# A change to a kernel

A Trainium2 kernel in raw Bass. Each change is traced through the code before it is run; then its result is given, and at the end why.

## The inputs

From the reference program:

~~~python
D_MODEL = 1024
BATCH = 1
SEQ = 512
DEPTH = 2
GRID_W = 64
Q_BLOCK = 128
N_BRANCHES = 4
BRANCH_WIDTH = 256
A_Q_HEADS = 4
A_KV_HEADS = 2
A_HEAD_DIM = 64
ROPE_THETA = 10000.0
SSM_HEADS = 4
SSM_HEAD_DIM = 64
SSM_GROUPS = 2
SSM_STATE = 128
SSM_CONV = 5
SSM_CHUNK = 128
DIFF_HEADS = 4
DIFF_QK_DIM = 32
DIFF_V_DIM = 64
REL_BUCKETS = 32
REL_MAX_DIST = 128
SGU_GROUPS = 4
SGU_GROUP_DIM = 64
SGU_CHUNK = 128
N_EXPERTS = 16
EC_CAPACITY = 2
D_FF_EXPERT = 1024
PLE_DIM = 256
EPS = 1e-6
IN_SIZES = (
    A_Q_HEADS * A_HEAD_DIM, A_KV_HEADS * A_HEAD_DIM, A_KV_HEADS * A_HEAD_DIM,
    SSM_HEADS * SSM_HEAD_DIM, SSM_HEADS * SSM_HEAD_DIM,
    SSM_GROUPS * SSM_STATE, SSM_GROUPS * SSM_STATE, SSM_HEADS, SSM_HEADS,
    DIFF_HEADS * 2 * DIFF_QK_DIM, DIFF_HEADS * 2 * DIFF_QK_DIM, DIFF_HEADS * DIFF_V_DIM,
    2 * SGU_GROUPS * SGU_GROUP_DIM,
)
IN_WIDTH = sum(IN_SIZES)
CONV_CH = SSM_HEADS * SSM_HEAD_DIM + 2 * SSM_GROUPS * SSM_STATE
HEAD_DIM = 64
BLOCK = 128
def setup_inputs(seed=0):
    out = dict(first_inputs(seed))
    for name, value in second_inputs(seed + 1).items():
        if name != "x":
            out[name + "_2"] = value
    return out
def setup_inputs(seed=0):
    import zlib
    import numpy as np
    out = dict(_drawn_inputs(seed))
    spreads = {}
    factors = {'g_qnorm': 8.0,
     'g_knorm': 8.0,
     'd_skip': 3.976,
     'g_sgu': 2.807,
     'b_spatial': 2.767,
     'g_ple': 4.825,
     'norm_g_2': 8.0,
     'b_ada_2': 6.608,
     'sinks_2': 64.0,
     'w_br_a_2': 2.898,
     'w_br_b_2': 2.775}
    for name, (base, spread) in spreads.items():
        noise = np.random.default_rng([zlib.crc32(name.encode()), seed]).standard_normal(out[name].shape)
        drawn = base * np.exp(spread * noise) if base else spread * noise
        out[name] = __import__('jax').numpy.asarray(drawn.astype(out[name].dtype))
    for name, factor in factors.items():
        out[name] = (out[name] * factor).astype(out[name].dtype)
    return out
~~~

## The kernel

This version passes the check below. Parts that the changes do not touch are left out, as marked.

~~~python
from contextlib import ExitStack
import math
import numpy as np
import concourse.bass as bass
from concourse import mybir
F32 = mybir.dt.float32
F32R = mybir.dt.float32r
ACT = mybir.ActivationFunctionType
ALU = mybir.AluOpType
AX_X = mybir.AxisListType.X
P = 128
S = 512
NT = S // P
D = 1024
KD = D // P
# ... lines 16 to 28 left out
SIGNALS = [
    "inputs_loaded", "stored", "vector_step", "scalar_step",
    "squares_ready", "var_ready", "root_ready", "rstd_ready", "scaled_by_vector", "scaled_by_scalar",
    "turned", "turned_taken_scalar",
# ... lines 33 to 36 left out
    "hi_ready", "lo_ready", "landed_0", "landed_1", "side_landed",
# ... lines 38 to 60 left out
def mixer_kernel(nc, a, out):
    with ExitStack() as ctx:
# ... lines 63 to 66 left out
        X = sb("residual", [P, NT, D])
# ... lines 68 to 80 left out
        Zr = sb("projected", [P, NT * IN1])
        merged = Zr[:, 0:4096].rearrange("p (c n) -> p c n", c=KD)
        merged_lo = nc.alloc_sbuf_tensor_at("merged_lo", [P, KD, S], F32R, offset=projected_at)
        merged_hi = nc.alloc_sbuf_tensor_at("merged_hi", [P, KD, S], F32R, offset=projected_at + 4 * 4096)
        merged2 = Zr[:, 6144:10240].rearrange("p (c n) -> p c n", c=KD)
# ... lines 86 to 90 left out
        T = sb("work", [P, 6144])
# ... lines 92 to 96 left out
        PS = ctx.enter_context(nc.psum_tensor("ps", [P, 8, 512], F32))
        ident, ones = consts[:, 0:P], consts[:, P:2 * P]
# ... lines 99 to 106 left out
        p_T = T[:, 4096:5120].rearrange("p (k n) -> p k n", k=2)
        ple_side = T[:, 5120:6144].rearrange("p (k n) -> p k n", k=2)
        def ple_side_w(l, c):
            return a["w_ple"][l, :, c * 512:(c + 1) * 512].rearrange("(k p) n -> p k n", p=P)
        U = Zr[:, 0:NT * D].rearrange("p (t d) -> p t d", t=NT)
        bias_tiles = R[:, 4096:4096 + 4 * 896].rearrange("p (h c) -> p h c", h=4)
        skew = nc.dram_tensor("skew_scratch", (4, P * 1025), F32, kind="Internal").ap()
        bias_rows = nc.dram_tensor("bias_scratch", (4, 1024), F32, kind="Internal").ap()
        x_saved = nc.dram_tensor("residual_scratch", (S, D), F32, kind="Internal").ap()
        gate_saved = nc.dram_tensor("gate_scratch", (DEPTH, D), F32, kind="Internal").ap()
        modulation_saved = nc.dram_tensor("modulation_scratch", (DEPTH, P, 16), F32, kind="Internal").ap()
        def z_view(width):
            return Zr[:, 0:NT * width].rearrange("p (t d) -> p t d", t=NT)
        def load_constants():
            s = signals.stage()
            onehot, rel = T[0:32, 0:1024], small[0:32, 0:4]
            rows = T[0:4, 2048:3072].rearrange("p (b n) -> p b n", b=2)
            with nc.Block() as block:
                @block.sync
                def _(e):
                    e.dma_start(rel, a["rel_bias"]).then_inc(s["inputs_loaded"], 16)
                    e.dma_start(onehot, a["c_onehot"]).then_inc(s["inputs_loaded"], 16)
                    e.dma_start(X[:, :, :], a["x"][0, :, :].rearrange("(t p) d -> p t d", p=P)).then_inc(s["landed_0"], 16)
                    e.dma_start(consts[:, :], a["c_mats"]).then_inc(s["landed_0"], 16)
                    e.wait_ge(s["stage_b"], 2)
                    e.dma_start(bias_rows.rearrange("h (b n) -> h b n", b=2), rows).then_inc(s["stored"], 16)
                    e.wait_ge(s["stored"], 16)
                    e.wait_ge(s["landed_0"], 32)
                @block.tensor
                def _(e):
                    e.wait_ge(s["inputs_loaded"], 32)
                    for c in range(2):
                        e.matmul(PS[0:4, c, :], rel, onehot[:, c * 512:(c + 1) * 512], start=True, stop=True).then_inc(s["stage_c"], 1)
                @block.scalar
                def _(e):
                    for c in range(2):
                        e.wait_ge(s["stage_c"], c + 1)
                        e.activation(rows[:, c, :], PS[0:4, c, :], ACT.Copy).then_inc(s["stage_b"], 1)
        def turn_tensor(e, s, jobs, free):
            for j, srcs in enumerate(jobs):
                if j >= 4:
                    e.wait_ge(s[free], j - 3)
                for t, src in enumerate(srcs):
                    n = src.shape[-1]
                    ins = e.transpose(PS[0:n, j % 4, t * P:(t + 1) * P], src, ident)
                ins.then_inc(s["turned"], 1)
        turned = T[:, 1024:3072].rearrange("p (b n) -> p b n", b=4)
        def turn_to_float32(e, s, n, scale_col=None, bias_col=None):
            for j in range(n):
                e.wait_ge(s["turned"], j + 1)
                if j >= 4:
                    e.wait_ge(s["lo_ready"], j - 3)
                dst, src = turned[:, j % 4, :], PS[:, j % 4, :]
                if scale_col is None:
                    ins = e.activation(dst, src, ACT.Copy)
                elif bias_col is None:
                    ins = e.activation(dst, src, ACT.Copy, scale=scale_col[:, j:j + 1])
                else:
                    ins = e.activation(dst, src, ACT.Identity, scale=scale_col[:, j:j + 1], bias=bias_col[:, j:j + 1])
                ins.then_inc(s["turned_taken_scalar"], 1)
        def scaled_hi(e, s, n, scale_col):
            for j in range(n):
                e.wait_ge(s["turned"], j + 1)
                e.activation(T_hi[:, j, :], PS[:, j % 4, :], ACT.Copy, scale=scale_col[:, j:j + 1]).then_inc(s["turned_taken_scalar"], 1)
        def scaled_lo(e, s, n, scale_col):
            for j in range(n):
                e.wait_ge(s["turned_taken_scalar"], j + 1)
                e.scalar_tensor_tensor(T_lo[:, j, :], PS[:, j % 4, :], scale_col[:, j:j + 1], T_hi[:, j, :].bitcast(F32), ALU.mult, ALU.subtract).then_inc(s["lo_ready"], 1)
        def split_turned(e, s, n):
            for j in range(n):
                e.wait_ge(s["turned_taken_scalar"], j + 1)
                e.tensor_copy(T_hi[:, j, :], turned[:, j % 4, :]).then_inc(s["hi_ready"], 1)
                e.wait_ge(s["hi_ready"], j + 1)
                e.tensor_tensor(T_lo[:, j, :], turned[:, j % 4, :], T_hi[:, j, :].bitcast(F32), ALU.subtract).then_inc(s["lo_ready"], 1)
        def exact_products(e, dst, t, slot, kh, width, halves=2):
            w_hi = W_hi[:, slot, 0:4 * width].rearrange("p (k n) -> p k n", k=4)
            w_lo = W_lo[:, slot, 0:4 * width].rearrange("p (k n) -> p k n", k=4)
            for k in range(4):
                for m, (x, w) in enumerate(((T_hi, w_hi), (T_hi, w_lo), (T_lo, w_hi))):
                    ins = e.matmul(dst, x[:, 4 * kh + k, t * P:(t + 1) * P], w[:, k, :],
                                   start=kh == 0 and k == 0 and m == 0, stop=kh == halves - 1 and k == 3 and m == 2)
            return ins
        def norm_stage(loads, scale_col, bias_col=None, experts_of=None, save=False, slabs=None, ple=None):
# ... lines 190 to 195 stand in the diff
                    signals.zero_other(e)
                    if experts_of is not None or slabs is not None:
                        e.sem_clear(range(slot_loaded[0].num, slot_loaded[-1].num + 1))
                    for dst, src in loads:
                        e.dma_start(dst, src).then_inc(s["inputs_loaded"], 16)
                    if save:
                        e.dma_start(x_saved.rearrange("(t p) d -> p t d", p=P), X[:, :, :]).then_inc(s["stored"], 16)
                    if slabs is not None:
                        for q in range(3):
                            e.dma_start(ring_land[:, q, :], slabs(q)).then_inc(slot_loaded[q] if q else s["slab_landed_0"], 16)
                    if experts_of is not None:
                        for v in range(6):
                            load_expert_weights(e, experts_of, 0, v)
                    if loads:
                        e.wait_ge(s["inputs_loaded"], 16 * len(loads))
                    if save:
                        e.wait_ge(s["stored"], 16)
                @block.scalar
                def _(e):
                    st = Tally()
                    e.activation(root, ident[:, 0:4], ACT.Sqrt).then_inc(s["scalar_step"], st.add("scalar_step"))
                    for t in range(2):
                        e.wait_ge(s[st.name], st.value)
                        e.activation(junk, X[:, t, :], ACT.Square, accum_out=ssq[:, t:t + 1]).then_inc(s["scalar_step"], st.add("scalar_step"))
                    e.wait_ge(s[st.name], st.value)
# ... lines 221 to 229 stand in the diff
                        e.wait_ge(slot_loaded[0], EXPERT_LOADS + 16)
                        e.activation(W_hi[:, 0, :], landing[:, 0, :], ACT.Copy).then_inc(s["slab_hi"], 1)
                    if bias_col is None:
                        scaled_hi(e, s, KD, scale_col)
                    else:
                        turn_to_float32(e, s, KD, scale_col, bias_col)
                    if slabs is not None:
                        e.wait_ge(s["slab_landed_0"], 16)
                        e.activation(ring_hi[:, 0, :], ring_land[:, 0, :], ACT.Copy).then_inc(s["slab_hi"], 1)
                @block.vector
                def _(e):
                    st = Tally()
                    for t in range(2, NT):
                        if t > 2:
                            e.wait_ge(s[st.name], st.value)
                        e.tensor_tensor_reduce(squares, X[:, t, :], X[:, t, :], 1.0, 0.0, ALU.mult, ALU.add, ssq[:, t:t + 1]).then_inc(s["vector_step"], st.add("vector_step"))
                    e.wait_ge(s[st.name], st.value)
                    e.wait_ge(s["squares_ready"], 1)
                    e.tensor_scalar(var, ssq, 1.0 / D, EPS, ALU.mult, ALU.add).then_inc(s["var_ready"], 1)
# ... lines 249 to 256 stand in the diff
                        split_turned(e, s, KD)
                    if ple is not None:
                        e.wait_ge(s["slab_hi"], 1)
                        e.tensor_tensor(W_lo[:, 0, :], landing[:, 0, :], W_hi[:, 0, :].bitcast(F32), ALU.subtract).then_inc(s["slab_lo"], 1)
                    if slabs is not None:
                        e.wait_ge(s["slab_hi"], 1)
                        e.tensor_tensor(ring_lo[:, 0, :], ring_land[:, 0, :], ring_hi[:, 0, :].bitcast(F32), ALU.subtract).then_inc(s["slab_lo"], 1)
                @block.tensor
                def _(e):
                    if ple is not None:
                        e.wait_ge(slot_loaded[2], EXPERT_LOADS + 32)
# ... lines 268 to 276 stand in the diff
        def split_lo(e, s, kh, width):
            n = 4 * width
            e.tensor_tensor(W_lo[:, kh, 0:n], landing[:, kh, 0:n], W_hi[:, kh, 0:n].bitcast(F32), ALU.subtract).then_inc(s["lo_ready"], 1)
        def land(e, s, kh, src, width):
            e.dma_start(landing[:, kh, 0:4 * width].rearrange("p (k n) -> p k n", k=4), src.rearrange("(k p) n -> p k n", p=P)).then_inc(s[f"landed_{kh}"], 16)
        def rope_tile(e, s, st, step, x, heads, parts, table, t, tmp_a, tmp_b):
            n = 64 // parts // 2
            cos, sin = table[:, 0, t, :], table[:, 1, t, :]
            ta = tmp_a.rearrange("p (h d) -> p h d", h=heads)
            xv = x.rearrange("p h (a b n) -> p h a b n", a=parts, b=2)
            tv = tmp_b.rearrange("p (h a b n) -> p h a b n", h=heads, a=parts, b=2)
            sv = sin.rearrange("p (a b n) -> p a b n", a=parts, b=2)
            e.tensor_tensor(ta, x, cos.unsqueeze(1).to_broadcast([P, heads, 64]), ALU.mult).then_inc(s[step], st.add(step))
            for b in range(2):
                e.tensor_tensor(tv[:, :, :, b, :], xv[:, :, :, 1 - b, :], sv[:, :, b, :].unsqueeze(1).to_broadcast([P, heads, parts, n]), ALU.mult).then_inc(s[step], st.add(step))
            e.wait_ge(s[st.name], st.value)
            e.tensor_tensor(x, ta, tmp_b.rearrange("p (h d) -> p h d", h=heads), ALU.add).then_inc(s[step], st.add(step))
        x_pad = R[:, 0:6 * 516].rearrange("p (c n) -> p c n", c=6)
        xc = R[:, 4096:7168].rearrange("p (c n) -> p c n", c=6)
        dt_land = R[:, 7168:7232]
        dt_hi = nc.alloc_sbuf_tensor_at("dt_hi", [P, KD, 8], F32R, offset=branches_at + 4 * 7232)
        dt_lo = nc.alloc_sbuf_tensor_at("dt_lo", [P, KD, 8], F32R, offset=branches_at + 4 * 7296)
        FRONT_SLABS = 11
        def front_stage(l):
            s = signals.stage()
            Z = z_view(IN1)
            decay = X[:, :, :].rearrange("p t d -> p (t d)").rearrange("p (d t h n) -> p d t h n", d=2, t=NT, h=4)
            xw = R[:, 0:2048].rearrange("p (d t n) -> p d t n", d=2, t=NT)
            prev = R[:, 2048:4096].rearrange("p (d t n) -> p d t n", d=2, t=NT)
            th = T[:, 0:1024].rearrange("p (b n) -> p b n", b=2)
            Y = T[:, 0:1024].rearrange("p (t n) -> p t n", t=NT)
            spread = T[:, 1024:3072].rearrange("p (b h n) -> p b h n", b=4, h=4)
            zs = T[:, 1024:2048].rearrange("p (t n) -> p t n", t=NT)
            off = T[:, 2048:3072].rearrange("p (b n) -> p b n", b=4)
            ssm_row, dskip, gain = T[:, 3072:3332], T[:, 3072:3076], T[:, 3076:3332]
            junk, tmp = T[:, 3332:3588], T[:, 3588:3844]
            tok = T[:, 4096:6144].rearrange("p (t n) -> p t n", t=NT)
            dt_T = Z[0:8, 0, Z_XBC:Z_XBC + 512]
            dt_taken = s["relu_used"]
            cwb = small[:, 0:36]
            cw = cwb.rearrange("p (c k) -> p c k", c=6)
            dt_row, dtb, alog, ea = small[:, 40:56], small[:, 40:48], small[:, 48:56], small[:, 56:64]
            dtx = small[:, 64:96].rearrange("p (t c) -> p t c", t=NT)
            sp = small[:, 96:128].rearrange("p (t c) -> p t c", t=NT)
            dta = small[:, 160:192].rearrange("p (t c) -> p t c", t=NT)
            delta = small[:, 512:544].rearrange("p (t c) -> p t c", t=NT)
            acs = small[:, 544:576].rearrange("p (d t h) -> p d t h", d=2, t=NT)
            r_last = small[:, 576:608].rearrange("p (d t h) -> p d t h", d=2, t=NT)
            to_end = small[:, 608:640].rearrange("p (d t h) -> p d t h", d=2, t=NT)
            ssq, var, root, rstd = (small[:, 8 * i + 328:8 * i + 332] for i in range(4))
            Xf = X[:, :, :].rearrange("p t d -> p (t d)")
            places = [R[:, D * n:D * (n + 1)] for n in range(6)] + [Xf[:, D * n:D * (n + 1)] for n in range(4)]
            c_row, c_tanh = T[:, 4096:5120], T[:, 5120:6144]
            ada, b_ada, g_ada = small[:, 352:376], small[:, 376:400], small[:, 400:408]
            ada_landed = [s["landed_0"], s["landed_1"]]
            ada_groups = [(g, range(5 * g, min(5 * g + 5, 24))) for g in range(5)]
            landed = [s["slab_landed_0"], s["slab_landed_1"], s["slab_landed_2"]]
            pairs = [(d, t) for d in range(2) for t in range(NT)]
            state_bank = (6, 7, 4, 5)
            def by_channel(q):
                return q < 3 or q >= 9
            def first_step(q):
                return 2 * q if q < 3 else 6 + 4 * (q - 3) if q < 9 else 30 + 2 * (q - 9)
            def last_step(q):
                return first_step(q) + (1 if by_channel(q) else 3)
            def tile_of(q, n):
                return 2 * q + n if q < 3 else 6 + 4 * ((q - 3) // 2) + n if q < 9 else 18 + 2 * (q - 9) + n
            def step_of_tile(o):
                return o if o < 6 else 10 + 8 * ((o - 6) // 4) + (o - 6) % 4 if o < 18 else o + 12
            def h4(ap):
                return ap.rearrange("p (h n) -> p h n", h=4)
            def spread_h(ap):
                return ap.unsqueeze(2).to_broadcast([P, 4, 64])
            with nc.Block() as block:
                @block.sync
                def _(e):
                    signals.zero_other(e)
                    e.dma_start(cwb, a["conv_wb"][l, :, :]).then_inc(s["inputs_loaded"], 16)
                    e.dma_start(dt_row, a["dt_row"][l, :].partition_broadcast(P)).then_inc(s["inputs_loaded"], 16)
                    e.dma_start(ssm_row, a["ssm_row"][l, :].partition_broadcast(P)).then_inc(s["inputs_loaded"], 16)
# ... lines 357 to 391 left out
                def _(e):
# ... lines 393 to 414 left out
                    def steps_of_dt():
                        e.wait_ge(s["lo_ready"], 1)
# ... lines 417 to 420 left out
                    def turn_dt():
                        e.wait_ge(dt_taken, 1)
                        for t in range(NT):
                            ins = e.transpose(PS[:, 6, t * 8:(t + 1) * 8], dt_T[:, t * P:(t + 1) * P], ident[0:8, 0:8])
# ... lines 425 to 434 left out
                    def turn_tokens(t):
                        e.wait_ge(s["xc_ready"], 4)
                        e.wait_ge(s["stage_f"], 8)
                        for c in range(4):
                            ins = e.transpose(PS[:, 4 + t, c * P:(c + 1) * P], xc[:, c, t * P:(t + 1) * P], ident)
                        ins.then_inc(s["turned"], 1)
                    def gram(t):
                        if t < 2:
                            e.wait_ge(s["xc_ready"], 6)
                            e.wait_ge(s["turned_taken_scalar"], t + 1)
# ... lines 445 to 449 left out
                    def states(t):
                        e.wait_ge(s["scaled_by_vector"], t + 1)
                        e.wait_ge(s["turned_taken_scalar"], 4)
# ... lines 453 to 527 left out
                def _(e):
                    st = Tally()
                    def to_hi(q):
# ... lines 531 to 534 left out
                        e.activation(ring_hi[:, q % 3, :], ring_land[:, q % 3, :], ACT.Copy).then_inc(s["slab_hi"], 1)
                    def evict(o):
# ... lines 537 to 539 left out
                        if o < 6:
                            e.activation(x_pad[:, o, 2:514], src, ACT.Copy).then_inc(s["dense_scalar"], 1)
                        elif o < 10:
                            e.activation(Z[:, t, Z_Z:Z_Z + 256], src[:, 0:256], ACT.Copy, scale=0.5)
                            e.activation(Z[:, t, C_V:C_V + 256], src[:, 256:512], ACT.Copy).then_inc(s["dense_scalar"], 1)
                        elif o < 14:
                            e.activation(Z[:, t, A_QK:A_QK + 512], src, ACT.Copy).then_inc(s["dense_scalar"], 1)
                        elif o < 18:
                            e.activation(Z[:, t, D_UV:D_UV + 512], src, ACT.Copy).then_inc(s["dense_scalar"], 1)
                        else:
                            e.activation(Z[:, o - 18, C_Q:C_Q + 512], src, ACT.Copy).then_inc(s["dense_scalar"], 1)
# ... lines 551 to 560 left out
                    def take_tokens(t):
                        e.wait_ge(s["turned"], t + 1)
                        e.activation(tok[:, t, :], PS[:, 4 + t, :], ACT.Copy).then_inc(s["turned_taken_scalar"], 1)
# ... lines 564 to 568 left out
                    e.activation(dt_hi[:, :, :], dt_land.rearrange("p (k n) -> p k n", k=KD), ACT.Copy).then_inc(s["hi_ready"], 1)
# ... lines 570 to 574 left out
                    e.activation(dt_T, PS[0:8, 7, :], ACT.Copy).then_inc(dt_taken, 1)
# ... lines 576 to 579 left out
                    e.activation(sp, sp, ACT.Exp, scale=-1.0).then_inc(s["scalar_step"], st.add("scalar_step"))
# ... lines 581 to 630 left out
                    e.activation(c_tanh, c_row, ACT.Tanh, scale=0.5).then_inc(s["exp_done"], 1)
# ... lines 632 to 634 left out
                def _(e):
# ... lines 636 to 646 left out
                    for t in range(NT):
                        e.wait_ge(s["turned_taken_scalar"], t + 1)
                        e.tensor_tensor(h4(Y[:, t, :]), h4(tok[:, t, 0:256]), spread_h(dskip), ALU.mult).then_inc(s["pool_ready"], 1)
                @block.vector
                def _(e):
# ... lines 652 to 691 left out
                    def scale_to_end(t):
# ... lines 693 to 696 left out
                        ins.then_inc(s["scaled_by_vector"], 1)
# ... lines 698 to 735 left out
                    e.tensor_tensor(dt_lo[:, :, :], dt_land.rearrange("p (k n) -> p k n", k=KD), dt_hi[:, :, :].bitcast(F32), ALU.subtract).then_inc(s["lo_ready"], 1)
# ... lines 737 to 782 left out
                    for t in range(NT):
                        e.wait_ge(s["turned_taken_scalar"], t + 1)
# ... lines 785 to 802 left out
                    inner(e.reciprocal(rstd, root))
                    after_inner()
                    for t in range(NT):
                        inner(e.scalar_tensor_tensor(Z[:, t, Z_XBC:Z_XBC + 256], Y[:, t, :], rstd[:, t:t + 1], gain, ALU.mult, ALU.mult))
# ... lines 807 to 820 left out
        def embedding_stage(l):
            s = signals.stage()
            sg = T[:, 0:2048].rearrange("p (b n) -> p b n", b=4)
            tmp = T[:, 2048:4096].rearrange("p (b n) -> p b n", b=4)
            with nc.Block() as block:
                @block.sync
                def _(e):
                    signals.zero_other(e)
                    for kh in range(2):
                        if kh:
                            e.wait_ge(s["lo_ready"], 1)
# ... lines 832 to 835 left out
                def _(e):
                    for q in range(2):
                        for kh in range(2):
                            if q or kh:
                                e.wait_ge(s["lo_ready"], 2 * q + kh)
# ... lines 841 to 869 left out
                def _(e):
# ... lines 871 to 874 left out
                    def add(q):
                        for t in range(NT):
                            d = X[:, t, q * 512:(q + 1) * 512]
# ... lines 878 to 889 left out
        chosen = T[:, 3072:3584].rearrange("p (t n) -> p t n", t=NT)
# ... lines 891 to 893 left out
        router_w = T[:, 4096:4224].rearrange("p (k n) -> p k n", k=KD)
        halves = [W[:, 2048 * n:2048 * (n + 1)] for n in range(6)] + [R[:, 2048 * n:2048 * (n + 1)] for n in range(3)]
        halves += [Zr[:, 2048 * n:2048 * (n + 1)] for n in range(2, 5)] + [spare[:, 2048 * n:2048 * (n + 1)] for n in range(4)]
# ... lines 897 to 909 left out
        def route_stage(l):
            s = signals.stage()
            wr, aff = router_w, affinity
            aff_T, left, mask, ones_row, rank = (T[0:N_EXP, 512 * i + 512:512 * i + 1024] for i in range(5))
            top = T[0:N_EXP, 256:264]
            scores_T = T[0:N_EXP, 3072:3584]
# ... lines 916 to 918 left out
            with nc.Block() as block:
# ... lines 920 to 926 left out
                def _(e):
                    e.wait_ge(s["lo_ready"], 1)
# ... lines 929 to 933 left out
                    for t in range(NT):
                        ins = e.transpose(PS[:, 0, t * N_EXP:(t + 1) * N_EXP], scores_T[:, t * P:(t + 1) * P], ident[0:N_EXP, 0:N_EXP])
                    ins.then_inc(s["stage_a"], 1)
                    e.wait_ge(s["stage_c"], 1)
                    for t in range(NT):
                        ins = e.transpose(PS[0:N_EXP, 1, t * P:(t + 1) * P], aff[:, t, :], ident)
                    ins.then_inc(s["stage_d"], 1)
                    e.wait_ge(s["stage_f"], 1)
                    for t in range(NT):
                        ins = e.transpose(PS[:, 2, t * N_EXP:(t + 1) * N_EXP], rank[:, t * P:(t + 1) * P], ident[0:N_EXP, 0:N_EXP])
                    ins.then_inc(s["stage_g"], 1)
                @block.scalar
                def _(e):
                    e.wait_ge(s["product_ready"], 1)
                    e.activation(scores_T, PS[0:N_EXP, 3, :], ACT.Copy).then_inc(s["product_taken"], 1)
# ... lines 949 to 951 left out
                    e.activation(aff_T, PS[0:N_EXP, 1, :], ACT.Copy).then_inc(s["stage_e"], 1)
# ... lines 953 to 956 left out
                def _(e):
# ... lines 958 to 960 left out
                    e.tensor_tensor(router_lo[:, :, :], wr, router_hi[:, :, :].bitcast(F32), ALU.subtract).then_inc(s["lo_ready"], 1)
# ... lines 962 to 993 left out
        def expert_stage(l, gain_col):
            s = signals.stage()
            xe = Zr[:, 10240:11264].rearrange("p (k n) -> p k n", k=KD)
            sig, hid, hid_T = (T[:, 1024 * i:1024 * i + 1024] for i in range(3))
# ... lines 998 to 1000 left out
            with nc.Block() as block:
# ... lines 1002 to 1018 left out
                def _(e):
                    def gather(i):
                        for k in range(KD):
                            for t in range(NT):
                                ins = e.matmul(PS[:, 6 + k // 4, (k % 4) * P:(k % 4 + 1) * P], U[:, t, k * P:(k + 1) * P],
# ... lines 1024 to 1026 left out
                    def pair(i2, par, last):
                        i = i2 * 2 + par
                        for t in range(NT):
                            e.transpose(PS[:, 4, t * P:(t + 1) * P], chosen[:, t, :], ident)
# ... lines 1031 to 1049 left out
                        for k in range(KD):
                            ins = e.transpose(PS[:, 6 + k // 4, (k % 4) * P:(k % 4 + 1) * P], hid[:, k * P:(k + 1) * P], ident)
# ... lines 1052 to 1062 left out
                        e.wait_ge(s["lo_ready"], i + 1)
                        for q in range(8):
# ... lines 1065 to 1067 left out
                            for part in (result_hi, result_lo):
                                ins = e.matmul(PS[:, q % 4, :], spread[:, t * P:(t + 1) * P], part[:, half, :], start=part is result_hi, stop=part is result_lo)
# ... lines 1070 to 1078 left out
                def _(e):
                    with e.Fori(0, n_pairs) as i:
                        e.wait_ge(s["rotated"], i + 1)
                        e.activation(spread[:, :], PS[:, 4, :], ACT.Copy).then_inc(s["output_ready"], 1)
# ... lines 1083 to 1085 left out
                        e.activation(hid_T[:, 0:512], PS[:, 6, :], ACT.Copy).then_inc(s["stage_f"], 1)
                        e.wait_ge(s["weights_free"], i * 12 + 12)
                        e.wait_ge(s["pool_ready"], i + 1)
                        e.activation(result_hi[:, :, :], PS[:, 4:6, :], ACT.Copy, scale=slot_weight).then_inc(s["output_taken"], 1)
                @block.vector
                def _(e):
# ... lines 1092 to 1096 left out
                    def pair(i, last):
# ... lines 1098 to 1111 left out
                        e.scalar_tensor_tensor(result_lo[:, :, :], PS[:, 4:6, :], slot_weight, result_hi[:, :, :].bitcast(F32), ALU.mult, ALU.subtract).then_inc(s["lo_ready"], 1)
                        if not last:
                            take_gathered(i + 1)
                        for q in range(8):
                            t, half = q // 2, q % 2
                            d = X[:, t, half * 512:(half + 1) * 512]
# ... lines 1118 to 1126 left out
        def layer2_stage(l):
            s = signals.stage()
            Xf = X[:, :, :].rearrange("p t d -> p (t d)")
            def tiles(ap, n):
                return ap.rearrange("p (c n) -> p c n", c=n)
            cq_T, ck_T, cv = tiles(Zr[:, 0:2048], 4), tiles(Zr[:, 2048:4096], 4), tiles(Zr[:, 4096:6144], NT)
# ... lines 1133 to 1136 left out
            keep = {1: Xf[:, 3072:3328], 2: Zr[:, 10240:10624], 3: Zr[:, 10624:11136]}
            ikw, bv_T, rot = Zr[:, 6144:6656], Zr[:, 6656:7168], Zr[:, 7168:7680]
            th = tiles(Zr[:, 7680:8704], 2)
            ln, wt = tiles(T[:, 0:2560], 2), tiles(T[:, 2560:5120], 2)
            relu = tiles(T[:, 5120:6144], 2)
            sg = tiles(T[:, 5120:6144], 2)
            Pr, Sl, PT = tiles(T[:, 0:2048], 4), tiles(T[:, 2048:4096], 4), tiles(T[:, 4096:5120], 2)
            row_out, tmp_out = T[:, 0:1024], T[:, 1024:1536].rearrange("p (b n) -> p b n", b=2)
# ... lines 1145 to 1154 left out
            def step(kind, taker, gives=None, **kw):
# ... lines 1156 to 1165 left out
                if gives is not None:
# ... lines 1167 to 1172 left out
            def copy_pair(name, first, dst, by, scale=1.0):
                q = weights(name)
                for h in range(2):
                    step("copy", by[h], (name, first + h), slab=q, half=h, dst=dst[:, first + h, :], rows=P, scale=scale)
# ... lines 1177 to 1195 left out
            step("copy", "V", ("ikw", 0), slab=q, half=0, dst=ikw[0:68, :], rows=68, scale=1.0)
            step("copy", "V", ("bk", 0), slab=q, half=1, dst=bk_T, rows=P, scale=1.0)
# ... lines 1198 to 1224 left out
            step("copy", "V", ("bv_T", 0), slab=q, half=0, dst=bv_T, rows=P, scale=1.0)
# ... lines 1226 to 1334 left out
            with nc.Block() as block:
                @block.sync
                def _(e):
                    signals.zero_other(e)
                    for q in range(slabs):
# ... lines 1340 to 1350 left out
                        if q == slabs - 4:
                            e.wait_ge(s["output_taken"], 8)
                            e.dma_start(X[:, :, :], x_saved.rearrange("(t p) d -> p t d", p=P)).then_inc(s["x_loaded"], 16)
                            e.dma_start(row_out, gate_saved[l, :].partition_broadcast(P)).then_inc(s["x_loaded"], 16)
                @block.tensor
                def _(e):
# ... lines 1357 to 1361 left out
                    def dense(i):
# ... lines 1363 to 1384 left out
                        elif kind == "turn_iw":
                            for t in range(NT):
                                ins = e.matmul(PS[:, b, 4 * t:4 * t + 4], ikw[64:68, t * P:(t + 1) * P], ident[64:68, 64:68], start=True, stop=True)
                        elif kind == "turn_bv":
                            for t in range(NT):
                                ins = e.transpose(PS[:, b, t * P:(t + 1) * P], bv_T[:, t * P:(t + 1) * P], ident)
# ... lines 1391 to 1416 left out
                    def logits(h):
# ... lines 1418 to 1422 left out
                        for kb in (0, 1, 3, 2):
# ... lines 1424 to 1427 left out
                            ins = e.matmul(z_ps[:, first:first + P], ident, neg_lt, start=False, stop=True)
# ... lines 1429 to 1447 left out
                    def attend(j):
                        def turn_probs(x):
                            for hh in range(2):
# ... lines 1451 to 1454 left out
                                for b in range(width(x) // P):
                                    ins = e.transpose(PS[:, 4 + hh, b * P:(b + 1) * P], Pr[:, u % 4, b * P:(b + 1) * P], ident)
# ... lines 1457 to 1501 left out
                def _(e):
                    st_ = Tally()
                    evicted, last = set(), -1
                    def to_hi(q):
# ... lines 1506 to 1509 left out
                        e.activation(ring_hi[:, q % 3, :], ring_land[:, q % 3, :], ACT.Copy).then_inc(s["slab_hi"], 1)
                    def merged_to_hi(c):
                        e.wait_ge(s["gate_done"], KD + c + 1)
                        e.activation(merged2_hi[:, c, :], merged2[:, c, :], ACT.Copy, scale=0.5).then_inc(s["merged_hi"], 1)
# ... lines 1514 to 1517 left out
                    def evict(i):
# ... lines 1519 to 1526 left out
                        if kind == "copy":
                            e.activation(st["dst"], PS[0:st["rows"], b, :], ACT.Copy, scale=st["scale"]).then_inc(s["dense_scalar"], 1)
                        elif kind == "tok":
                            e.activation(st["dst"], PS[:, b, 0:256], ACT.Copy).then_inc(s["dense_scalar"], 1)
                        elif kind == "turn_bv":
                            e.activation(bv, PS[:, b, :].rearrange("p (t n) -> p t n", t=NT), ACT.Copy).then_inc(s["dense_scalar"], 1)
                        elif kind == "silu":
                            if st["before"] is not None:
                                e.wait_ge(s["dense_vector"], st["before"])
                            e.activation(th[:, st["n"] % 2, :], PS[:, b, :], ACT.Tanh, scale=0.5).then_inc(s["dense_scalar"], 1)
# ... lines 1537 to 1541 left out
                        elif kind == "gate":
# ... lines 1543 to 1547 left out
                            e.activation(sg[:, g % 2, :], PS[:, b, :], ACT.Tanh, scale=0.5).then_inc(s["dense_scalar"], 1)
# ... lines 1549 to 1552 left out
                    def front(h):
# ... lines 1554 to 1559 left out
                        e.activation(z, z_ps, ACT.Copy).then_inc(s["stick_copied"], 1)
# ... lines 1561 to 1563 left out
                        e.activation(v, v, ACT.Exp, scale=-1.0).then_inc(s["scalar_step"], st_.add("scalar_step"))
# ... lines 1565 to 1569 left out
                    def attend(j):
                        def exps(x):
# ... lines 1572 to 1575 left out
                            for hh in range(2):
# ... lines 1577 to 1581 left out
                                if job["sinks"] is not None:
                                    h = job["sinks"][hh]
                                    e.activation(extra[:, u:u + 1], sink_row[:, h:h + 1], ACT.Exp, bias=nmax[:, u:u + 1]).then_inc(s["sink_done"], 1)
                        def take_probs(x):
                            n = width(x)
                            for hh in range(2):
# ... lines 1588 to 1591 left out
                                e.activation(PT[:, hh, 0:n], PS[:, 4 + hh, 0:n], ACT.Copy).then_inc(s["probs_turned_taken"], 1)
# ... lines 1593 to 1608 left out
                def _(e):
# ... lines 1610 to 1623 left out
                    def evict(i):
# ... lines 1625 to 1633 left out
                        if kind == "copy":
                            if st["scale"] == 1.0:
                                e.tensor_copy(st["dst"], PS[0:st["rows"], b, :]).then_inc(s["dense_vector"], 1)
                            else:
                                e.tensor_scalar(st["dst"], PS[0:st["rows"], b, :], st["scale"], None, ALU.mult).then_inc(s["dense_vector"], 1)
# ... lines 1639 to 1692 left out
                        elif kind == "out":
# ... lines 1694 to 1698 left out
                            inner(e.tensor_tensor(X[:, t, c], X[:, t, c], tmp_out[:, i % 2, :], ALU.add))
# ... lines 1700 to 1713 left out
                    def attend(j):
# ... lines 1715 to 1719 left out
                        def normalize(x):
# ... lines 1721 to 1725 left out
                            if jobs[x]["sinks"] is not None:
# ... lines 1727 to 1734 left out
                        def maxima(x):
# ... lines 1736 to 1747 left out
                            for hh in range(2):
                                col = slice(u + hh, u + hh + 1)
                                e.wait_ge(s["logits_taken"], u + hh + 1)
                                if job["sinks"] is None:
# ... lines 1752 to 1797 left out
        def late_stage(l):
# ... lines 1799 to 1801 left out
            sums = X[:, :, :].rearrange("p t d -> p (t d)").rearrange("p (c n) -> p c n", c=KD)
            def tiles(ap, n):
                return ap.rearrange("p (c n) -> p c n", c=n)
            QK, Pr, PT, sg = tiles(T[:, 0:2048], 4), tiles(T[:, 2048:4096], 4), tiles(T[:, 4096:5120], 2), tiles(T[:, 5120:6144], 2)
            side = rope_T[:, :, :].rearrange("p c (k n) -> p c k n", k=2)
            wide = [Z[:, t, 1024:1536] for t in range(NT)]
            qk_gain, sq, rope, turn_tmp = tiles(T[:, 2048:2432], 6), T[:, 2432:2816], T[:, 2816:3328].rearrange("p (c t n) -> p c t n", c=2, t=NT), T[:, 3328:3712]
            ws, wst = tiles(T[:, 4096:4608], 4), tiles(T[:, 4608:5120], 4)
# ... lines 1810 to 1822 left out
            def step(kind, by, gives=None, **kw):
# ... lines 1824 to 1826 left out
                if gives is not None:
# ... lines 1828 to 1910 left out
            with nc.Block() as block:
                @block.sync
                def _(e):
# ... lines 1914 to 1932 left out
                    for q in range(3, slabs):
                        if q == 19:
                            e.wait_ge(s["merged_ready"], KD)
                            e.dma_start(X[:, :, :], x_saved.rearrange("(t p) d -> p t d", p=P)).then_inc(s["x_loaded"], 16)
# ... lines 1937 to 1942 left out
                def _(e):
# ... lines 1944 to 1948 left out
                    def dense(i):
# ... lines 1950 to 1957 left out
                        if kind == "turn":
                            if st["after"] is not None:
                                e.wait_ge(s[st["after"][0]], st["after"][1])
                            for t, src in enumerate(st["srcs"]):
                                ins = e.transpose(PS[:, b, t * P:(t + 1) * P], src, ident)
# ... lines 1963 to 1990 left out
                    def attend(j):
                        def turn_probs(x):
                            if x < 8:
                                for hh in range(2):
# ... lines 1995 to 1998 left out
                                    for b in range(NT):
                                        ins = e.transpose(PS[:, 4 + hh, b * P:(b + 1) * P], Pr[:, u % 4, b * P:(b + 1) * P], ident)
# ... lines 2001 to 2004 left out
                            for b in range(NT):
                                ins = e.transpose(PS[:, 4 + x % 2, b * P:(b + 1) * P], Pr[:, 2 * x % 4, b * P:(b + 1) * P], ident)
# ... lines 2007 to 2049 left out
                def _(e):
                    st_ = Tally()
                    evicted, last = set(), -1
                    def to_hi(q):
# ... lines 2054 to 2057 left out
                        e.activation(ring_hi[:, q % 3, :], ring_land[:, q % 3, :], ACT.Copy).then_inc(s["slab_hi"], 1)
                    def merged_to_hi(c):
                        e.wait_ge(s["merged_sum"], c + 1)
                        e.activation(merged_hi[:, c, :], sums[:, c, :], ACT.Copy, scale=0.5).then_inc(s["merged_hi"], 1)
                    def evict(i):
# ... lines 2063 to 2069 left out
                        if st["kind"] == "turn":
                            e.activation(st["dst"], PS[:, i % 2, :], ACT.Copy).then_inc(s["dense_scalar"], 1)
                        else:
# ... lines 2073 to 2075 left out
                            e.activation(sg[:, g % 2, :], PS[:, i % 2, :], ACT.Tanh, scale=0.5).then_inc(s["dense_scalar"], 1)
# ... lines 2077 to 2084 left out
                    def attend(j):
# ... lines 2086 to 2095 left out
                        def take_probs(x):
                            if x < 8:
                                for hh in range(2):
# ... lines 2099 to 2101 left out
                                    e.activation(PT[:, hh, :], PS[:, 4 + hh, :], ACT.Copy).then_inc(s["probs_turned_taken"], 1)
# ... lines 2103 to 2105 left out
                            e.activation(PT[:, x % 2, :], PS[:, 4 + x % 2, :], ACT.Copy).then_inc(s["probs_turned_taken"], 1)
# ... lines 2107 to 2114 left out
                    for what, n in order:
# ... lines 2116 to 2122 left out
                        elif what == "gelu_b":
                            evict(last)
                            for t in range(NT):
                                e.wait_ge(s["stage_c"], t + 1)
                                e.activation(wide[t], wide[t], ACT.Sigmoid, scale=C).then_inc(s["stage_d"], 1)
# ... lines 2128 to 2142 left out
                def _(e):
# ... lines 2144 to 2155 left out
                    def evict(i):
# ... lines 2157 to 2191 left out
                        else:
                            d = X[:, st["t"], (st["i"] // 4) * 256:(st["i"] // 4 + 1) * 256]
# ... lines 2194 to 2340 left out
        def row_norm_stage(gain_name, store):
            s = signals.stage()
            gain = T[:, 0:D]
            junk = T[:, D:2 * D]
            ssq, var, root, rstd = (small[:, 4 * i:4 * i + 4] for i in range(4))
            with nc.Block() as block:
                @block.sync
                def _(e):
# ... lines 2349 to 2353 left out
                    if store:
                        for t in range(NT):
                            e.wait_ge(s["stage_a"], t + 1)
                            e.dma_start(out[0, t * P:(t + 1) * P, :], X[:, t, :]).then_inc(s["stored"], 16)
                        e.wait_ge(s["stored"], 16 * NT)
                @block.scalar
                def _(e):
                    st = Tally()
                    for t in range(NT):
                        if t:
                            e.wait_ge(s[st.name], st.value)
                        e.activation(junk, X[:, t, :], ACT.Square, accum_out=ssq[:, t:t + 1]).then_inc(s["scalar_step"], st.add("scalar_step"))
# ... lines 2366 to 2368 left out
                def _(e):
# ... lines 2370 to 2372 left out
                    e.reciprocal(rstd, root).then_inc(s["rstd_ready"], 1)
                    e.wait_ge(s["rstd_ready"], 1)
                    e.wait_ge(s["inputs_loaded"], 16)
                    for t in range(NT):
                        e.scalar_tensor_tensor(X[:, t, :], X[:, t, :], rstd[:, t:t + 1], gain, ALU.mult, ALU.mult).then_inc(s["stage_a"], 1)
# ... lines 2378 to 2390 left out
        with nc.Fori(0, DEPTH) as l:
# ... lines 2392 to 2394 left out
            norm_stage([(gain_col, columns("g_moe", l)), (router_w, a["w_router"][l, :, :].rearrange("(k p) n -> p k n", p=P))], gain_col, experts_of=l)
# ... lines 2396 to 2409 left out
def shape_constants():
# ... lines 2411 to 2417 left out
    mats = np.concatenate([np.eye(P), np.ones((P, P)), le, le.T, neg(lt), neg(le.T), neg(le), np.tile(np.arange(64), (P, 1)), (i % 64)[:, None], swap, twice, twice_swap, -le.T.astype(np.float32), -np.ones((P, P))], 1).astype(np.float32)
# ... lines 2419 to 2428 left out
    rope_T = np.stack([np.concatenate([c2, c2], 1).T, np.concatenate([s2, s2], 1).T], 1).astype(np.float32)
# ... lines 2430 to 2441 left out
def kernel(**inputs):
# ... lines 2443 to 2455 left out
    def by_rank(v, axis, start, groups, ranks):
# ... lines 2457 to 2460 left out
        turned = _np.swapaxes(cut, axis, axis + 1).reshape(lead + (n,) + tail)
        return _np.concatenate([v[index + (slice(0, start),)], turned, v[index + (slice(start + n, None),)]], axis)
# ... lines 2463 to 2505 left out
~~~

## The check

Each version is built for the chip and then run in the instruction-level simulator with its race detector on. The run must end, and the outputs must be finite and agree with the reference within bounds. A version can fail by a data race, a semaphore race, a deadlock, NaN or inf, wrong values, a read of memory that it has not written, or a refusal by the build. The simulator fills memory that was never written with NaN and refuses most reads of bytes that still belong to an earlier tile.

## Change 1, to the kernel above

~~~diff
--- before.py
+++ after.py
@@ -190,6 +190,7 @@
             s = signals.stage()
             junk, squares = T[:, 0:D], T[:, 3072:3072 + D]
             ssq, var, root, rstd = (small[:, 4 * i:4 * i + 4] for i in range(4))
+            diagonal = Zr[:, 0:NT * P].rearrange("p (t n) -> p t n", t=NT)
             with nc.Block() as block:
                 @block.sync
                 def _(e):
@@ -221,9 +222,6 @@
                     e.activation(junk[:, 0:1], ssq[:, 0:1], ACT.Copy).then_inc(s["squares_ready"], 1)
                     e.wait_ge(s["var_ready"], 1)
                     e.activation(root, var, ACT.Sqrt).then_inc(s["root_ready"], 1)
-                    e.wait_ge(s["rstd_ready"], 1)
-                    for t in range(2, NT):
-                        e.activation(U[:, t, :], X[:, t, :], ACT.Copy, scale=rstd[:, t:t + 1]).then_inc(s["scaled_by_scalar"], 1)
                     if loads:
                         e.wait_ge(s["inputs_loaded"], 16 * len(loads))
                     if ple is not None:
@@ -249,8 +247,8 @@
                     e.wait_ge(s["root_ready"], 1)
                     e.reciprocal(rstd, root).then_inc(s["rstd_ready"], 1)
                     e.wait_ge(s["rstd_ready"], 1)
-                    for t in range(2):
-                        e.tensor_scalar(U[:, t, :], X[:, t, :], rstd[:, t:t + 1], None, ALU.mult).then_inc(s["scaled_by_vector"], 1)
+                    for t in range(NT):
+                        e.tensor_scalar(diagonal[:, t, :], ident, rstd[:, t:t + 1], None, ALU.mult).then_inc(s["scaled_by_vector"], 1)
                     if bias_col is None:
                         scaled_lo(e, s, KD, scale_col)
                     else:
@@ -268,9 +266,15 @@
                         for t in range(NT):
                             for k in range(2):
                                 e.matmul(PS[:, 4 + t, :], p_T[:, k, t * P:(t + 1) * P], ple_side[:, k, :], start=k == 0, stop=k == 1)
-                    e.wait_ge(s["scaled_by_scalar"], 2)
-                    e.wait_ge(s["scaled_by_vector"], 2)
-                    turn_tensor(e, s, [[U[:, t, k * P:(k + 1) * P] for t in range(NT)] for k in range(KD)], free="lo_ready" if bias_col is None else "turned_taken_scalar")
+                    free = s["lo_ready" if bias_col is None else "turned_taken_scalar"]
+                    for k in range(KD):
+                        if k >= 4:
+                            e.wait_ge(free, k - 3)
+                        for t in range(NT):
+                            if k == 0:
+                                e.wait_ge(s["scaled_by_vector"], t + 1)
+                            ins = e.matmul(PS[:, k % 4, t * P:(t + 1) * P], X[:, t, k * P:(k + 1) * P], diagonal[:, t, :], start=True, stop=True)
+                        ins.then_inc(s["turned"], 1)
         def split_hi(e, s, kh, width):
             n = 4 * width
             e.activation(W_hi[:, kh, 0:n], landing[:, kh, 0:n], ACT.Copy).then_inc(s["hi_ready"], 1)
~~~

### Trace

1. The diff by hunk.
   - Hunk 1 adds a view `diagonal = Zr[:, 0:NT * P]`, columns 0 to 511 of `Zr`, shape [128, 4, 128].
   - Hunk 2, scalar queue: removes the wait on `rstd_ready` and the two activations that write `U[:, 2, :]` and `U[:, 3, :]` and increment `scaled_by_scalar`.
   - Hunk 3, vector queue: replaces the two `tensor_scalar` writes of `U[:, 0, :]` and `U[:, 1, :]` with four writes of `diagonal[:, t, :]` from `ident`; `scaled_by_vector` now reaches 4.
   - Hunk 4, tensor queue: replaces two waits and `turn_tensor` on `U` with matmuls of `X` slices against `diagonal` into banks `k % 4`; `turned` and the `free` semaphore stay.

2. Hunk 1: does the new view collide with loads in flight? `U = Zr[:, 0:NT * D]` covers columns 0 to 4095, so `diagonal` lies inside it, in `U[:, 0, 0:512]`. The expert weights that load during this stage use `halves` places, whose `Zr` part starts at 2048 * 2 = 4096. The new writes touch only bytes that the old `U` writes also touched, at the same point of the vector queue, after `rstd_ready`. No new overlap arises.

3. Hunk 2: what went with the removed wait? The scalar queue waited on `rstd_ready` because its activations read `rstd` as `scale`. Both readers are gone. The next scalar work is the `inputs_loaded` wait, the optional `ple` work, then `scaled_hi`, which starts with `e.wait_ge(s["turned"], j + 1)`. `turned` rises only after matmuls that waited on `scaled_by_vector`, which follows `rstd`. The remaining printed scalar work reads no `rstd`, so the order stands.

4. Hunk 3: is `rstd` read safely on its own queue? The Trainium skill, on the Vector engine, says a [P, 1] statistic used by the next instruction can be read stale unless a semaphore separates them. The line `e.wait_ge(s["rstd_ready"], 1)` stands between the reciprocal and the loop. The four products write disjoint 128-column blocks and read `ident`, loaded once in `load_constants`. For t = 0 the result is a diagonal matrix with `rstd[p, 0]` at (p, p) and zeros elsewhere; t = 3 writes columns 384 to 511. Every byte of `diagonal` is written before the matmuls read it.

5. Hunk 4, values: a matmul gives lhsT.T @ rhs. With lhsT `X[:, t, k*128:(k+1)*128]` (tokens by channels) and rhs the diagonal, out[d, tok] = X[tok, d] * rstd[tok]. That is the transpose of the scaled tile, [128, 128], as the old transposes of `U` gave. Both operands are SBUF tiles used as float32. The moving width is 128, well under one bank.

6. Hunk 4, waits: at k = 0 the queue waits `scaled_by_vector` >= 1, 2, 3, 4 before t = 0..3. Four increments come, so the last is met. At k = 1 no wait is needed, all four diagonals being present. At k = 4 it waits `free` >= 1, at k = 7 >= 4; `lo_ready` or `turned_taken_scalar` counts eight, one per slot, so bank k % 4 is released by job k - 4. `turn_tensor` used the same `j - 3`. No cycle: vector's diagonals come before `scaled_lo`, which follows scalar, which follows `turned`.

7. Hunk 4, PSUM: four matmuls with `start=True` share bank k % 4, each on its own 128 columns. The skill page on PSUM says the flag clears bits over the bank, not data, and none of these accumulates afterwards. The `ple` products sit in banks 4 to 7. The bank is read only after `turned`, whose increment is on the t = 3 matmul, and matmuls complete in program order. Settled.

8. `scaled_by_scalar` now has no increment in this stage, and its only printed wait here is removed too. Nothing printed in the stage hangs on it.

9. Who else reads `U`? Its writers in `norm_stage` are now all gone: tiles 0 and 1 in hunk 3, tiles 2 and 3 in hunk 2. In `expert_stage` the gather reads it: `e.matmul(PS[:, 6 + k // 4, (k % 4) * P:(k % 4 + 1) * P], U[:, t, k * P:(k + 1) * P],`. For t = 0, k = 0..3 that is now `Zr` columns 0 to 511, the four diagonals. For t = 0, k = 4 it is columns 512 to 639; for t = 3, k = 7 columns 3968 to 4095.

10. Does another stage fill `U` between? The loop calls `norm_stage([(gain_col, ...), (router_w, ...)], gain_col, experts_of=l)`, and the experts take `gain_col` themselves in `expert_stage(l, gain_col)`, which fits a gather of the normalised tokens without gain, exactly what the removed lines stored. The expert weight places skip columns 0 to 4095, keeping `U` live across routing. The printed lines of `route_stage` work in `T`, small tiles and PSUM and write no `Zr`; parts of it are left out, but no printed line of it names `U`.

11. What do those columns hold instead? `Zr` is the projection buffer, filled by `front_stage` through `Z` (the `A_QK`, `C_V`, `D_UV` and `C_Q` blocks) and reused as `merged` at columns 0 to 4095. These are activations of the earlier mixer part of the layer, written and finite. So the gather picks stale projection or merge values, and diagonal rows for t = 0, in place of normalised residual rows. Not every writer of these columns is printed, so a never-written byte cannot be wholly excluded, but the earlier fills make finite stale data the likelier reading.

12. Effect: each expert gets rows unrelated to its tokens, runs its feed-forward, and `result_hi` and `result_lo` are weighted and added into `X`. This happens in both passes of `nc.Fori(0, DEPTH)`, on every schedule. Stage blocks still separate the stale reads from earlier writes, so no race is needed to see it.

13. Weighing: the transposition by diagonal is sound in value, waits and banks. The certain fault is the lost `U`, which `expert_stage` still reads. The forecast is a run that ends, with finite outputs that miss the reference; a read of unwritten bytes or NaN from the stale columns is the lesser possibility.

Verdict before the run: it gives wrong values (chance of passing: 4 in 100).

### Result

The version read memory that it had not written, or went out of bounds.

~~~text
RuntimeError: Attempt to read data for sbuf tensor projected (id: 14) accessed memory that's potentially conflicting with
  - merged_lo_53 (line 83, 
~~~

## Trying a fix

Steps 9 to 11 found this fault: `expert_stage` gathers from `U`, which change 1 stopped writing. The cut message names `projected`, the tensor `Zr`, and `merged_lo_53` (line 83), whose 4096 columns from `projected_at` are U's bytes. Experts need all four tiles, with `diagonal` outside `U`.

~~~diff
--- before.py
+++ after.py
@@ -191,5 +191,5 @@
             junk, squares = T[:, 0:D], T[:, 3072:3072 + D]
             ssq, var, root, rstd = (small[:, 4 * i:4 * i + 4] for i in range(4))
-            diagonal = Zr[:, 0:NT * P].rearrange("p (t n) -> p t n", t=NT)
+            diagonal = T[:, 0:NT * P].rearrange("p (t n) -> p t n", t=NT)
             with nc.Block() as block:
                 @block.sync
@@ -223,4 +223,8 @@
                     e.wait_ge(s["var_ready"], 1)
                     e.activation(root, var, ACT.Sqrt).then_inc(s["root_ready"], 1)
+                    if experts_of is not None:
+                        e.wait_ge(s["rstd_ready"], 1)
+                        for t in range(NT):
+                            e.activation(U[:, t, :], X[:, t, :], ACT.Copy, scale=rstd[:, t:t + 1]).then_inc(s["scaled_by_scalar"], 1)
                     if loads:
                         e.wait_ge(s["inputs_loaded"], 16 * len(loads))
~~~

The expert norm writes all 4096 columns of `U` again, while the diagonal products still feed the transposition. `diagonal` takes `T` columns 0 to 511, inside `junk`; the last `junk` write raises `squares_ready`, which vector awaits before `var`, so reuse is ordered. `turned` starts at column 1024. The scalar wait adds no cycle. The risks are a left-out reader of `U` after another norm, or completion of the new writes at the block's end, where `T_lo` sets the same demand. Chance of passing: 86 in 100.

The patched version passed the check.

The run bears out the missing `U` writes, and the patch cures the fault (the patched version was not run on a chip). The move of `diagonal` to `T` was not tested alone. In the expert norm it gives up the removal of the scaling pass: scalar writes all four tiles before `scaled_hi`, where it wrote two before the change. Vector could instead write some of them after the diagonals.

## Why change 1 failed

The check refuses most reads of bytes that still belong to an earlier tile, as its statement says; the message shows that an overlap by `offset=projected_at` counts. Before the change, the writes of `U` in `norm_stage` went through `Zr` and took the bytes back before the gather. A chip has no such ownership check; by the code it would feed the experts `merged_lo` remnants and diagonals, so it would be harmed by wrong values (not run).

The trace in hindsight. Step 9 found the missing writes and their reader. Step 11 went wrong: "the earlier fills make finite stale data the likelier reading". It named `Z` and `merged`, both views of `Zr`, and assumed that the last writer used that name. It never looked at `merged_lo = nc.alloc_sbuf_tensor_at("merged_lo", [P, KD, S], F32R, offset=projected_at)`, printed directly after `merged`. That line, with the check's refusal of bytes of an earlier tile, pointed to a refused read.

Step 13 repeated the error by ranking wrong values first and never naming the refusal over ownership, which stops the run before any output exists. Step 12's wrong values would appear only where nothing checks ownership.

The transposition by diagonal, closed in steps 4 to 7, stayed in the patched version, with `diagonal` moved to `T`, and passed there.

To carry over. When a change drops the writes of a buffer, find all the readers that remain, in this stage and in later ones, then list every other tensor whose bytes overlap it, at the same offset or not. If one of those wrote the bytes last, this check refuses most reads of them before values are compared.
